# A change to a kernel

A Trainium2 kernel in raw Bass. Each change is traced through the code before it is run; then its result is given, and at the end why.

## The inputs

From the reference program:

~~~python
D_MODEL = 1024
BATCH = 1
SEQ = 512
DEPTH = 2
GRID_W = 64
CTX_LEN = 256
HEAD_DIM = 64
A_HEADS = 8
A_KV_HEADS = 2
B_HEADS = 8
WIN_R = 8
WIN_C = 16
C_HEADS = 4
C_DK = 128
C_DV = 128
CONV_K = 5
CHUNK = 64
Q_BLOCK = 128
D_FF = 4 * D_MODEL
N_BRANCH = 3
ROPE_BASE = 10000.0
EPS = 1e-6
A_Q = A_HEADS * HEAD_DIM
A_KV = A_KV_HEADS * HEAD_DIM
B_W = B_HEADS * HEAD_DIM
C_K = C_HEADS * C_DK
C_V = C_HEADS * C_DV
BRANCH_W = A_Q
IN_SPLITS = (A_Q, A_KV, A_KV, B_W, B_W, B_W, 2 * C_K + C_V, C_V, 2 * C_HEADS, 2 * C_HEADS, N_BRANCH * D_MODEL)
IN_OFFSETS = [int(o) for o in np.cumsum(IN_SPLITS)[:-1]]
N_IN = sum(IN_SPLITS)
F32 = jnp.float32
kernel_name = 'hybrid_dit_gqa_natten_gdelta'
_drawn_inputs = setup_inputs
def setup_inputs(seed: int = 0) -> dict:
    key = jax.random.key(seed)
    ks = jax.random.split(key, 24)
    def nrm(k, shape, scale):
        return scale * jax.random.normal(k, shape, F32)
    def gain(k, shape):
        return 1.0 + 0.02 * jax.random.normal(k, shape, F32)
    dt = jnp.exp(jax.random.uniform(ks[10], (DEPTH, 2, C_HEADS), F32, math.log(1e-3), math.log(1e-1)))
    return {
        'x': nrm(ks[0], (BATCH, SEQ, D_MODEL), 1.0),
        'c': nrm(ks[1], (BATCH, D_MODEL), 1.0),
        'ctx': nrm(ks[2], (BATCH, CTX_LEN, D_MODEL), 1.0),
        'c_ctx': nrm(ks[3], (D_MODEL,), 1.0),
        'w_mod': nrm(ks[4], (DEPTH, D_MODEL, 6 * D_MODEL), 0.5 * D_MODEL ** -0.5),
        'b_mod': nrm(ks[5], (DEPTH, 6 * D_MODEL), 0.01),
        'norm_mix': gain(ks[6], (DEPTH, D_MODEL)),
        'w_in': nrm(ks[7], (DEPTH, D_MODEL, N_IN), D_MODEL ** -0.5),
        'q_norm_a': gain(ks[8], (DEPTH, HEAD_DIM)),
        'k_norm_a': gain(ks[9], (DEPTH, HEAD_DIM)),
        'rpb_b': nrm(ks[11], (DEPTH, B_HEADS, 2 * WIN_R - 1, 2 * WIN_C - 1), 0.1),
        'conv_c': nrm(ks[12], (DEPTH, CONV_K, 2 * C_K + C_V), CONV_K ** -0.5),
        'a_log_c': jnp.log(jax.random.uniform(ks[13], (DEPTH, 2, C_HEADS), F32, 1.0, 16.0)),
        'dt_bias_c': dt + jnp.log(-jnp.expm1(-dt)),
        'o_norm_c': gain(ks[14], (DEPTH, C_DV)),
        'w_branch': nrm(ks[15], (DEPTH, N_BRANCH, BRANCH_W, D_MODEL), BRANCH_W ** -0.5),
        'w_out': nrm(ks[16], (DEPTH, D_MODEL, D_MODEL), D_MODEL ** -0.5),
        'norm_ffn': gain(ks[17], (DEPTH, D_MODEL)),
        'w_ffn1': nrm(ks[18], (DEPTH, D_MODEL, D_FF), D_MODEL ** -0.5),
        'w_ffn2': nrm(ks[19], (DEPTH, D_FF, D_MODEL), D_FF ** -0.5),
        'norm_final': gain(ks[20], (D_MODEL,)),
    }
def setup_inputs(seed=0):
    import zlib
    import numpy as np
    out = dict(_drawn_inputs(seed))
    spreads = {}
    factors = {'b_mod': 2.698,
     'norm_mix': 8.0,
     'q_norm_a': 8.0,
     'k_norm_a': 8.0,
     'rpb_b': 23.861,
     'o_norm_c': 8.0,
     'norm_ffn': 4.414,
     'norm_final': 8.768}
    for name, (base, spread) in spreads.items():
        noise = np.random.default_rng([zlib.crc32(name.encode()), seed]).standard_normal(out[name].shape)
        drawn = base * np.exp(spread * noise) if base else spread * noise
        out[name] = jnp.asarray(drawn.astype(out[name].dtype))
    for name, factor in factors.items():
        out[name] = (out[name] * factor).astype(out[name].dtype)
    return out
~~~

## The kernel

This version passes the check below. Parts that the changes do not touch are left out, as marked.

~~~python
from contextlib import ExitStack
import numpy as np
import concourse.bass as bass
from concourse import mybir
F32 = mybir.dt.float32
F32R = mybir.dt.float32r
ALU = mybir.AluOpType
ACT = mybir.ActivationFunctionType
AX = mybir.AxisListType
P = 128
D = 1024
KC = D // P
LAT, CTX = 512, 256
TOK = LAT + CTX
TT, LT = TOK // P, LAT // P
# ... lines 16 to 53 left out
    pair = (i % HD) // 2
# ... lines 55 to 70 left out
    def mark(self, *key, by=1):
        self.n += by
        self.book[(self.name,) + key] = self.n
        return self.sem, by
    def at(self, *key):
        if self.book["final"]:
            return self.sem, self.book[(self.name,) + key]
        return self.sem, 1
def program(nc, a, out, x_store, skew, bias_rows, z_store, book):
    book["final"] = book.get("final", False)
    with ExitStack() as ctx:
# ... lines 82 to 98 left out
        eps = sb("eps", [P, 2])
# ... lines 100 to 127 left out
        qT, kT = r(0, 4, TOK), r(3072, 4, TOK)
# ... lines 129 to 136 left out
        craw = r(U0, 2, TOK + 8)
        cacc = r(U0 + 2048, 2, TOK + 8)
        csq, crr = r(U0 + 4096, 2, TOK), r(U0 + 6144, 2, TOK)
# ... lines 140 to 147 left out
        gex = sb("gex", [P, TT, 4, 8])
# ... lines 149 to 169 left out
        tiles = ([4, 5, 0, 1, 2, 3], [5, 4, 3, 2, 1, 0])
# ... lines 171 to 173 left out
        later_mods = [(0, cb) for cb in range(4, 12)] + [(1, cb) for cb in range(12)]
        mod_steps = {(4 * n // 3 // 5, 4 * n // 3 % 5): m for n, m in enumerate(later_mods)}
# ... lines 176 to 181 stand in the diff
            return v.unsqueeze(1).to_broadcast([P, C_H, HALF])
        def along(v, n=P):
# ... lines 184 to 196 left out
        act_done, dve_done, pool_done, pe_done = sig("act_done"), sig("dve_done"), sig("pool_done"), sig("pe_done")
# ... lines 198 to 213 left out
        def pair(*key):
            return PS[book.get(("ps",) + key, 0) % 4]
        def free(*key, by=2):
            return ps_free[book.get(("ps",) + key, 0) % 4], by
# ... lines 218 to 301 left out
        def weights(pe, l, name, i=0):
            pe.wait_ge(*pool_done.at("wlo", l, name, i))
            s = where[l, name, i][2] % NSPL
            return slot_view(wh, s, l, name, i), slot_view(wl, s, l, name, i)
# ... lines 306 to 308 left out
        def _(pe):
            turn["n"] = 0
            mm, tr = nc.tensor.matmul, nc.tensor.transpose
            def project(key, w, ntok, rhs=None, kn=KC, m0=0, ready=None, ps=None, done=True):
                (ah, al), (rh, rl) = w, rhs or (hh, hl)
                ps = take(pe, *key)
                for t0, t1 in ((0, LAT), (LAT, TOK))[:1 if ntok == LAT else 2]:
                    for k in range(kn):
                        if ready and t0 == 0:
                            pe.wait_ge(*ready(k))
                        ahk, alk = ah[:, k, m0:m0 + P], al[:, k, m0:m0 + P]
                        mm(ps[:, t0:t1], ahk, rh[:, k, t0:t1], start=(k == 0), stop=False)
                        mm(ps[:, t0:t1], ahk, rl[:, k, t0:t1], start=False, stop=False)
                        last = mm(ps[:, t0:t1], alk, rh[:, k, t0:t1], start=False, stop=(k == kn - 1))
                last.then_inc(*filled(*key))
# ... lines 324 to 435 left out
            def delta_decays(l, s, d):
                pe.wait_ge(*pool_done.at("R", l, s, d))
# ... lines 438 to 452 left out
            def delta_keys(l, s):
                key_products(take(pe, "G", l, s), kT, l, s).then_inc(*filled("G", l, s))
            def delta_queries(l, s):
                key_products(take(pe, "Q", l, s), qT, l, s).then_inc(*filled("Q", l, s))
# ... lines 457 to 462 left out
            def norm(l, which, ntok):
                ps = take(pe, "ss", l, which)
                for k in range(KC):
                    pe.wait_ge(*act_done.at("sq", l, which, k))
                    for t0, t1 in ((0, LAT), (LAT, TOK))[:1 if ntok == LAT else 2]:
                        last = mm(ps[:, t0:t1], ones, sq_n[:, k % 2, t0:t1], start=(k == 0), stop=(k == KC - 1))
# ... lines 469 to 472 left out
            for l in range(DEPTH):
# ... lines 474 to 492 left out
                else:
                    norm(l, "mix", TOK)
# ... lines 495 to 501 stand in the diff
                        gate_project(l, p - 12)
                    if p == 1:
                        project(("baT", l), weights(pe, l, "ba"), TOK)
                        slot_read(l, "ba", 0, "baT", l)
                    if p == 2:
                        pe.wait_ge(*read("baT", l))
                        ps = take(pe, "ba", l)
# ... lines 509 to 515 stand in the diff
                            b = 32 * t
                            mm(ps[:, b:b + 4], cst[:, C_UI:C_UI + P], gt[:, t, 0:4], start=True, stop=True)
                            mm(ps[:, b + 4:b + 8], cst[:, C_LI:C_LI + P], gt[:, t, 4:8], start=True, stop=True)
# ... lines 519 to 523 left out
                        last.then_inc(*filled("gc", l))
                    if p >= 3 and c_order[p - 3] < 8:
# ... lines 526 to 532 stand in the diff
                        turn_values(("ktok", l, p - 5), kT[:, p - 5, :], dve_done.at("l2", l, p - 1), ktok)
                    if 6 <= p < 10:
                        turn_values(("vtok", l, p - 6), vT4[:, p - 6, :], act_done.at("silu", l, p + 2), vtok)
                gate_project(l, 3)
                pe.wait_ge(*read("ktok", l, 3))
# ... lines 538 to 544 stand in the diff
                    for i in range(5):
                        for d in range(2):
# ... lines 547 to 566 left out
                    for d in range(2):
                        pe.wait_ge(*pool_done.at("kbe", l, s, d))
# ... lines 569 to 579 left out
                    for c in range(2):
# ... lines 581 to 586 left out
                        for d in range(2):
                            pe.wait_ge(*pool_done.at("vb", l, s, d))
# ... lines 589 to 601 left out
                        out_wanted = want_out(l, tiles[0][s])
                        o = [so[d][rows[d], 512:1024] for d in range(2)]
                        if out_wanted:
                            for d in range(2):
                                pe.wait_ge(*pool_done.at("qd", l, s, d))
                            for h in range(C_H):
# ... lines 608 to 615 stand in the diff
                        for h in range(C_H):
                            for d in range(2):
# ... lines 618 to 623 left out
                        if out_wanted:
                            for d in range(2):
                                pe.wait_ge(*pool_done.at("AQ", l, s, d))
# ... lines 627 to 632 left out
                for m in range(4):
                    project(("qk", l, m), weights(pe, l, "qa", m), TOK if l == 0 else LAT)
# ... lines 635 to 642 left out
                for m in range(2):
                    project(("qk", l, 4 + m), weights(pe, l, "ka", m), TOK)
                    slot_read(l, "ka", m, "qk", l, 4 + m)
                project(("vaT", l), weights(pe, l, "va"), TOK)
                slot_read(l, "va", 0, "vaT", l)
                turn_values(("va", l), vraw[:, 0, :], read("vaT", l), va)
                for j in range(6):
# ... lines 650 to 652 left out
                    for t0, t1 in ((0, LAT), (LAT, TOK))[:1 if n == LAT else 2]:
                        last = mm(ps[:, t0:t1], blk, asq[:, t0:t1], start=True, stop=True)
# ... lines 655 to 703 left out
        def attention_scalar(eng, l):
            work = att_pairs(l)
            for p in range(len(work) + 2):
                if p < len(work):
                    br, hp, t = work[p]
                    n = key_tiles(br, t) * P
                    for u in range(2):
# ... lines 711 to 716 left out
                        nc.scalar.activation(prob[br][p % 2][:, u, 0:n], score_ps(l, p)[u][:, 0:n], ACT.Exp,
                                             bias=stat[:, sl, 0:1], accum_out=stat[:, sl, 1:2])\
# ... lines 719 to 738 left out
        def _(sp):
# ... lines 740 to 743 left out
            for n, (l, name, i, kn, pieces, _) in enumerate(slots):
# ... lines 745 to 753 left out
                if n >= NRAW:
                    before = slots[n - NRAW][:3]
                    if slots[n - NRAW][5]:
                        sp.wait_ge(*pool_done.at("wlo", *before))
# ... lines 758 to 773 left out
        def _(act):
            A = nc.scalar.activation
            def norm(l, which, ntok):
                for k in range(KC):
# ... lines 778 to 784 left out
                    A(sq_n[:, k % 2, 0:ntok], xT[:, k, 0:ntok], ACT.Square).then_inc(*act_done.mark("sq", l, which, k))
                act.wait_ge(*full("ss", l, which))
                act.wait_ge(*dve_done.at("eps"))
# ... lines 788 to 793 left out
                for k in range(KC):
                    if which == "fin":
                        act.wait_ge(*pool_done.at("hx", l, which, k))
                        A(fin_T[:, k, 0:ntok], ht[:, k % 3, 0:ntok], ACT.Copy, scale=pcols[:, 0, k:k + 1])\
                            .then_inc(*act_done.mark("fin", k))
                    else:
                        act.wait_ge(*dve_done.at("aff", l, which, k))
                        A(hh[:, k, 0:ntok], ht[:, k % 3, 0:ntok], ACT.Copy).then_inc(*act_done.mark("hhi", l, which, k))
            sent = [0]
            def high(l, name, i=0, ahead=2, cap=None):
                last = where[l, name, i][2] + ahead
                last = min(last, len(order) - 1 if cap is None else where[cap][2])
                while sent[0] <= last:
# ... lines 807 to 812 left out
                    A(slot_view(wh, n % NSPL, *slot), w, ACT.Copy).then_inc(*act_done.mark("whi", *slot))
# ... lines 814 to 818 left out
            A(ccol[:, :, 0:2].rearrange("p k c -> p c k"), craw_c[:, :, :], ACT.Silu).then_inc(*act_done.mark("ccol"))
            for l in range(DEPTH):
                nt = TOK if l == 0 else LAT
                if l == 0:
                    for t in range(TT):
                        act.wait_ge(*full("x", t))
                        A(xT[:, :, t * P:t * P + P], pair("x", t)[:, :].rearrange("p (k n) -> p k n", k=KC), ACT.Copy)\
# ... lines 826 to 839 left out
                def silu_gate(l, m):
                    high(l, "z", m, cap=(l, "z", 3))
                    act.wait_ge(*full("z", l, m))
                    A(z_early[:, m, 0:nt], pair("z", l, m)[:, 0:nt], ACT.Silu).then_inc(*free("z", l, m))
                act.wait_ge(*dve_done.at("craw0", l))
                for p in range(15):
                    if p < 12:
                        j = c_order[p]
                        high(l, "c", j, cap=(l, "z", 3))
                        act.wait_ge(*full("c", l, j))
# ... lines 850 to 863 stand in the diff
                    if p == 2:
                        decays(l)
                    if 2 <= p < 14 and c_order[p - 2] < 8:
                        j = c_order[p - 2]
# ... lines 868 to 880 stand in the diff
                silu_gate(l, 3)
                for m in range(4):
# ... lines 883 to 886 left out
                A(gex[:, :, 2:4, :].rearrange("p t a b -> p t (a b)"), gcs[:, :, 16:32], ACT.Exp)\
                    .then_inc(*act_done.mark("gex2", l))
                act.wait_ge(*dve_done.at("gdiff", l))
                A(gex[:, :, 1, :], gtmp[:, :, :], ACT.Exp).then_inc(*act_done.mark("gex1", l))
                def delta_decays(l, s, d):
# ... lines 892 to 894 left out
                    A(flat(wbuf[d]), flat(wbuf[d]), ACT.Exp, scale=-1.0).then_inc(*act_done.mark("W", l, s, d))
# ... lines 896 to 898 left out
                def delta_queries(l, s):
                    if s == 0:
                        act.wait_ge(*z_saved.at(l))
                    act.wait_ge(*full("Q", l, s))
                    for d in range(2):
                        if s:
                            act.wait_ge(*full("so", l, 2 * s - 1, d))
                        A(flat(aqbuf[d]), pair("Q", l, s)[:, 512 * d:512 * d + 256], ACT.Copy)\
                            .then_inc(*free("Q", l, s, by=1))
                def delta_turned(l, s):
                    act.wait_ge(*full("AT", l, s))
                    for d in range(2):
                        A(flat(tbuf[d]), pair("AT", l, s)[:, 512 * d:512 * d + 256], ACT.Copy)\
                            .then_inc(*free("AT", l, s, by=1))
# ... lines 913 to 919 stand in the diff
                            act.wait_ge(*full("pw", l, s, d, i))
                            if i == 0:
                                act.wait_ge(*dve_done.at("A", l, s, d))
                            A(flat(power(d, i)[2]), pair("pw", l, s, d, i)[:, 0:256], ACT.Copy)\
                                .then_inc(*free("pw", l, s, d, i, by=1 if i < 4 else 2))
                    for d in range(2):
                        act.wait_ge(*full("kcd", l, s, d))
                        A(cdbuf[d].rearrange("p c h n -> p c (h n)"),
                          pair("kcd", l, s, d)[:, :].rearrange("p (c n) -> p c n", c=2)[:, :, 0:256], ACT.Copy, scale=-1.0)\
# ... lines 929 to 932 left out
                    for c in range(2):
                        for d in range(2):
                            n, lo = 2 * s + c, 64 * (c if d == 0 else 1 - c)
                            act.wait_ge(*full("vn", l, n))
                            A(flat(vnbuf[d])[lo:lo + 64, :], pair("vn", l, n)[lo:lo + 64, 512 * d:512 * d + 512], ACT.Copy)\
                                .then_inc(*free("vn", l, n, by=1))
                            if s == TT - 1 and 2 * c + d < 3:
# ... lines 940 to 946 stand in the diff
                    act.wait_ge(*full("qk", l, j))
                    A(qk[:, j, 0:n], pair("qk", l, j)[:, 0:n], ACT.Copy).then_inc(*free("qk", l, j))
                    if j == 1:
                        act.wait_ge(*dve_done.at("oss", l))
                        A(small[:, 0:24], small[:, 0:24], ACT.Sqrt, scale=1.0 / P, bias=eps[:, 0:1])\
# ... lines 952 to 954 left out
                A(vraw[:, 0, :], pair("vaT", l)[:, 0:TOK], ACT.Copy).then_inc(*free("vaT", l))
                act.wait_ge(*full("va", l))
                A(flat(va), pair("va", l)[:, 0:TOK], ACT.Copy).then_inc(*free("va", l))
                act.wait_ge(*read("va", l))
                for j in range(6):
# ... lines 960 to 962 left out
                    A(asq[:, 0:n], qk[:, j, 0:n], ACT.Square).then_inc(*act_done.mark("asq", l, j))
                    act.wait_ge(*full("ass", l, j))
                    A(arr[:, 0:n], pair("ass", l, j)[:, 0:n], ACT.Sqrt, scale=1.0 if j < 4 else 1.0 / HD,
                      bias=eps[:, 1:2] if j < 4 else eps[:, 0:1])\
                        .then_inc(*free("ass", l, j))
                    for x in (2 * j, 2 * j + 1):
# ... lines 969 to 971 left out
                        if x < 8:
                            act.wait_ge(*full(name, l, m))
                            dst, sc = (qB, kB)[x // 4][:, m, :], (SCALE, 1.0)[x // 4]
                            A(windowed(dst[:, 0:LAT]),
                              pair(name, l, m)[:, 0:LAT].rearrange("p (r g c) -> p r g c", r=8, g=8), ACT.Copy, scale=sc)\
                                .then_inc(*free(name, l, m, by=2 if n == LAT else 1))
                            if n == TOK:
                                A(dst[:, LAT:TOK], pair(name, l, m)[:, LAT:TOK], ACT.Copy, scale=sc)\
                                    .then_inc(*free(name, l, m, by=1))
                        else:
# ... lines 982 to 984 left out
                            A(windowed(vraw[:, m % 2, 0:LAT]),
                              pair("vbT", l, m)[:, 0:LAT].rearrange("p (r g c) -> p r g c", r=8, g=8), ACT.Copy)\
                                .then_inc(*free("vbT", l, m, by=1))
                            A(vraw[:, m % 2, LAT:TOK], pair("vbT", l, m)[:, LAT:TOK], ACT.Copy)\
                                .then_inc(*free("vbT", l, m, by=1))
                attention_scalar(act, l)
                def branch_high(l, n, k):
                    A(ohi[n][:, k, 0:nt], (oA, oB, oC)[n][:, k, 0:nt], ACT.Copy).then_inc(*act_done.mark("ohi", l, n, k))
# ... lines 993 to 1003 left out
                for k in range(KC):
                    act.wait_ge(*dve_done.at("merge", l, 23))
                    A(hh[:, k, 0:nt], mT[:, k, 0:nt], ACT.Copy).then_inc(*act_done.mark("mhi", l, k))
# ... lines 1007 to 1009 left out
                for j in range(FF // P):
# ... lines 1011 to 1019 left out
                    A(fh[:, j // GF % 2, j % GF, 0:nt], f, ACT.Copy).then_inc(*act_done.mark("fhi", l, j))
# ... lines 1021 to 1026 left out
            for t in range(LT):
                act.wait_ge(*full("fin", t))
                A(r(16384 + 1024 * t, 1024), pair("fin", t)[:, :], ACT.Copy).then_inc(*free("fin", t))
        @block.vector
        def _(dve):
            V = nc.vector
            def inverse_root(l, which, ntok):
                dve.wait_ge(*read("ss", l, which))
                V.reciprocal(rs_n[:, 0:ntok], rs_n[:, 0:ntok]).then_inc(*dve_done.mark("rs", l, which))
            def norm(l, which, ntok):
# ... lines 1037 to 1041 left out
                for k in range(KC + 1):
                    if k < KC:
                        dve.wait_ge(*pool_done.at("hx", l, which, k))
# ... lines 1045 to 1055 left out
            def attention(l):
                work = att_pairs(l)
                for p in range(len(work) + 2):
                    if p < len(work):
# ... lines 1060 to 1062 left out
                        for u in range(2):
                            ps, sl = score_ps(l, p)[u], 2 * (p % 4) + u
                            if br == "B" and t < LT:
                                h = 2 * hp + u
                                dve.wait_ge(*pool_done.at("E", l, h))
                                V.tensor_tensor(ps[:, 0:256], ps[:, 0:256], ebias[:, h % 4, (1, 0, 0, 2)[t], :], ALU.add)\
                                    .then_inc(*dve_done.mark("bias", l, p, u))
                                dve.wait_ge(*dve_done.at("bias", l, p, u))
                            V.tensor_reduce(stat[:, sl, 0:1], ps[:, 0:n], AX.X, ALU.max, negate=True)\
                                .then_inc(*dve_done.mark("max", l, p, u))
                    if 1 <= p <= len(work):
                        sums = stat[:, 2 * ((p - 1) % 4):2 * ((p - 1) % 4) + 2, 1:2]
                        dve.wait_ge(*act_done.at("exp", l, p - 1, 1))
                        V.reciprocal(sums, sums).then_inc(*dve_done.mark("rsum", l, p - 1))
                    if p >= 2:
# ... lines 1078 to 1084 left out
                        V.tensor_tensor(o, ps, inv, ALU.mult).then_inc(*dve_done.mark("o", l, p - 2))
# ... lines 1086 to 1110 left out
            def norm_gain(l, w):
                dve.wait_ge(*read("modT", l, 6 * w + 3))
                V.scalar_tensor_tensor(out=gains[:, l, w, :, :], in0=modcs[:, l, 24 * w + 8:24 * w + 16, :], scalar=1.0,
                                       in1=along(pcols[:, l, R_MIX + 8 * w:R_MIX + 8 * w + 8], 2),
                                       op0=ALU.add, op1=ALU.mult).then_inc(*dve_done.mark("gain", l, w))
            V.memset(eps[:, 0:1], EPS)
            V.memset(eps[:, 1:2], HD * EPS).then_inc(*dve_done.mark("eps"))
            V.memset(ccol[:, :, :], 0.0).then_inc(*dve_done.mark("ccol0"))
            for l in range(DEPTH):
                nt = TOK if l == 0 else LAT
                pcol, modc = pcols[:, l, :], modcs[:, l, :, :]
                if l == 0:
# ... lines 1123 to 1129 left out
                        modulation(0, cb)
                        modulation_columns(0, cb)
# ... lines 1132 to 1138 stand in the diff
                    V.tensor_tensor(gt[:, :, :], pair("ba", l)[:, 0:96].rearrange("p (t n) -> p t n", t=TT)[:, :, 8:16],
                                    abc[:, 1, :].unsqueeze(1).to_broadcast([P, TT, 8]), ALU.add)\
                        .then_inc(*free("ba", l, by=1))
                    dve.wait_ge(*read("ba", l))
                    V.scalar_tensor_tensor(out=gtmp[:, :, :], in0=gt[:, :, :], scalar=-1.0, in1=gt[:, :, :],
                                           op0=ALU.mult, op1=ALU.max).then_inc(*dve_done.mark("absa", l))
# ... lines 1145 to 1151 left out
                    V.scalar_tensor_tensor(out=gt[:, :, :], in0=gt[:, :, :], scalar=-1.0,
                                           in1=abc[:, 0, :].unsqueeze(1).to_broadcast([P, TT, 8]),
                                           op0=ALU.mult, op1=ALU.mult).then_inc(*dve_done.mark("g", l))
                    V.tensor_scalar(nbeta[:, :, :], bg[:, :, 0:8], -1.0, None, ALU.mult)\
# ... lines 1156 to 1158 left out
                V.memset(craw[:, :, :], 0.0).then_inc(*dve_done.mark("craw0", l))
                for p in range(15):
                    if p < 12:
                        j = c_order[p]
# ... lines 1163 to 1168 stand in the diff
                                ins = V.tensor_scalar(cacc[:, j % 2, 0:W], craw[:, j % 2, 0:W], tap, None, ALU.mult)
                            else:
                                dve.wait_ge(*dve_done.at("tap", l, j, q - 1))
                                ins = V.scalar_tensor_tensor(out=cacc[:, j % 2, 0:W], in0=craw[:, j % 2, q:q + W],
                                                             scalar=tap, in1=cacc[:, j % 2, 0:W], op0=ALU.mult, op1=ALU.add)
# ... lines 1174 to 1191 stand in the diff
                            dve.wait_ge(*full(name, l, m))
                            V.tensor_copy(dst[:, :, m * P:m * P + P],
# ... lines 1194 to 1199 left out
                V.tensor_tensor(gex[:, :, 0, :], gex[:, :, 0, :], bg[:, :, 0:8], ALU.mult)\
                    .then_inc(*dve_done.mark("gb", l))
                dve.wait_ge(*z_saved.at(l))
                V.memset(state[:, 0, :, :], 0.0).then_inc(*dve_done.mark("S0", l))
                seen = set()
# ... lines 1205 to 1211 stand in the diff
                def delta_keys(l, s, d):
                    dve.wait_ge(*act_done.at("W", l, s, d))
                    dve.wait_ge(*full("G", l, s))
                    V.tensor_tensor(flat(pbuf[d]), pair("G", l, s)[:, 512 * d:512 * d + 256], flat(wbuf[d]), ALU.mult)\
                        .then_inc(*free("G", l, s, by=1))
                    dve.wait_ge(*(read if d else read_first)("G", l, s))
                    dve.wait_ge(*pool_done.at("MB", l, s, d))
                    V.tensor_tensor(pbuf[d], pbuf[d], p2buf[d], ALU.mult).then_inc(*dve_done.mark("A", l, s, d))
# ... lines 1220 to 1227 left out
                for d in range(2):
                    delta_keys(l, 0, d)
                for s in range(TT):
# ... lines 1231 to 1251 left out
                    for c in range(2):
# ... lines 1253 to 1257 left out
                        for d in range(2):
                            dve.wait_ge(*(pe_done.at("S", l, n, d, 0) if out_wanted else full("so", l, n, d)))
                            dve.wait_ge(*pool_done.at("Sdec", l, n, d))
# ... lines 1261 to 1281 left out
                dve.wait_ge(*pool_done.at("osq", l))
# ... lines 1283 to 1285 left out
                V.reciprocal(small[:, 32:32 + 4 * to], small[:, 0:4 * to]).then_inc(*dve_done.mark("orr", l))
                dve.wait_ge(*dve_done.at("orr", l))
                ov = Otok[:, 0:to, :].rearrange("p t (h n) -> p (t h) n", h=C_H)
                V.tensor_tensor(ov, ov, along(small[:, 32:32 + 4 * to]), ALU.mult).then_inc(*dve_done.mark("onrm", l))
                for t in range(to):
# ... lines 1291 to 1293 left out
                    V.scalar_tensor_tensor(out=oC[:, :, t * P:t * P + P],
                                           in0=pair("oT", l, t)[:, 0:512].rearrange("p (h n) -> p h n", h=C_H),
                                           scalar=pcol[:, R_ONORM:R_ONORM + 1], in1=siluz[:, :, t * P:t * P + P],
                                           op0=ALU.mult, op1=ALU.mult).then_inc(*free("oT", l, t))
                for j in range(6):
                    n = TOK if j >= 4 else nt
                    dve.wait_ge(*read("ass", l, j))
                    V.reciprocal(arr[:, 0:n], arr[:, 0:n]).then_inc(*dve_done.mark("arr", l, j))
                    dve.wait_ge(*dve_done.at("arr", l, j))
                    g = pcol[:, (R_QN if j < 4 else R_KN):(R_QN if j < 4 else R_KN) + 1]
                    V.scalar_tensor_tensor(out=qk[:, j, 0:n], in0=qk[:, j, 0:n], scalar=g, in1=arr[:, 0:n],
                                           op0=ALU.mult, op1=ALU.mult).then_inc(*dve_done.mark("qkn", l, j))
# ... lines 1306 to 1308 left out
                    dve.wait_ge(*pool_done.at("cos", l, j))
# ... lines 1310 to 1328 left out
                for x in range(24):
# ... lines 1330 to 1333 left out
                    V.tensor_tensor(g if n else acc, pair("br", l, x)[:, 0:nt], g, ALU.mult).then_inc(*free("br", l, x))
# ... lines 1335 to 1345 left out
                def residual(key, j, gate):
                    dve.wait_ge(*full(*key))
                    sp_ = spans(nt)
                    for t0, t1, c in sp_:
                        V.scalar_tensor_tensor(out=xT[:, j, t0:t1], in0=pair(*key)[:, t0:t1],
                                               scalar=modc[:, gate + j, c:c + 1], in1=xT[:, j, t0:t1],
                                               op0=ALU.mult, op1=ALU.add).then_inc(*free(*key, by=2 // len(sp_)))
# ... lines 1353 to 1356 left out
                for g in range(NG + 1):
                    if g < NG:
                        for j in range(GF * g, GF * g + GF):
                            f = ftmp[:, j % 2, 0:nt]
                            dve.wait_ge(*read("ff1", l, j))
                            V.tensor_tensor(f, f, f, ALU.mult).then_inc(*dve_done.mark("fsq", l, j))
# ... lines 1363 to 1374 left out
        def _(pool):
# ... lines 1376 to 1401 left out
            def split(l, name, i=0):
# ... lines 1403 to 1405 left out
                G.tensor_tensor(slot_view(wl, n % NSPL, l, name, i), w,
                                slot_view(wh, n % NSPL, l, name, i).bitcast(F32), ALU.subtract)\
                    .then_inc(*pool_done.mark("wlo", l, name, i))
            def normed(l, which, ntok, ks=range(KC)):
                pool.wait_ge(*dve_done.at("rs", l, which))
                for k in ks:
                    if k >= 3:
                        pool.wait_ge(*(act_done.at("fin", k - 3) if which == "fin" else dve_done.at("h", l, which, k - 3)))
                    G.tensor_tensor(ht[:, k % 3, 0:ntok], xT[:, k, 0:ntok], rs_n[:, 0:ntok], ALU.mult)\
                        .then_inc(*pool_done.mark("hx", l, which, k))
            for l in range(DEPTH):
                load_params(l)
            for l in range(DEPTH):
# ... lines 1419 to 1431 left out
                pool.wait_ge(*pool_done.at("hx", l, "mix", KC - 1))
# ... lines 1433 to 1449 left out
                def delta_masks(l, s, d):
                    t = tiles[d][s]
# ... lines 1452 to 1457 left out
                    G.tensor_tensor(rbuf[d], over_heads(masks[m_cum[d]]), along(gt[:, t, 4 * d:4 * d + 4], HALF), ALU.mult)\
                        .then_inc(*pool_done.mark("R", l, s, d))
                def delta_betas(l, s, d):
                    t = tiles[d][s]
                    if s:
                        pool.wait_ge(*full("X", l, s - 1, d, 4))
                    G.tensor_tensor(p2buf[d], over_heads(masks[m_strict[d]]), along(nbeta[:, t, 4 * d:4 * d + 4], HALF),
                                    ALU.mult).then_inc(*pool_done.mark("MB", l, s, d))
                def delta_queries(l, s, d):
                    t = tiles[d][s]
                    pool.wait_ge(*read("bc", l, s, d))
                    G.tensor_tensor(qdbuf[s % 2][d], qT[:, :, t * P:t * P + P].rearrange("p h (c n) -> p c h n", c=2),
                                    qdbuf[s % 2][d], ALU.mult).then_inc(*pool_done.mark("qd", l, s, d))
                    pool.wait_ge(*read("Q", l, s))
                    pool.wait_ge(*act_done.at("W", l, s, d))
                    G.tensor_tensor(aqbuf[d], aqbuf[d], wbuf[d], ALU.mult).then_inc(*pool_done.mark("QW", l, s, d))
                    pool.wait_ge(*pool_done.at("QW", l, s, d))
                    G.tensor_tensor(aqbuf[d], aqbuf[d], over_heads(masks[m_aq[d]]), ALU.mult)\
                        .then_inc(*pool_done.mark("AQ", l, s, d))
                def delta_keys(l, s, d):
                    t = tiles[d][s]
                    if s == 0:
                        pool.wait_ge(*read("vtok", l, 3))
                        pool.wait_ge(*read("ktok", l, 3))
                        pool.wait_ge(*dve_done.at("gb", l))
                        pool.wait_ge(*z_saved.at(l))
                    if s:
                        pool.wait_ge(*full("so", l, 2 * s - 1, d))
                    G.tensor_tensor(kbuf[d], ktok[:, t, :].rearrange("p (h n) -> p h n", h=C_H),
                                    along(gex[:, t, 0, 4 * d:4 * d + 4]), ALU.mult)\
                        .then_inc(*pool_done.mark("kbe", l, s, d))
                    G.tensor_tensor(vbbuf[d], vtok[:, t, :].rearrange("p (h n) -> p h n", h=C_H),
                                    along(bg[:, t, 4 * d:4 * d + 4]), ALU.mult).then_inc(*pool_done.mark("vb", l, s, d))
                def state_decay(l, s, c):
                    for d in range(2):
# ... lines 1493 to 1498 stand in the diff
                            .then_inc(*pool_done.mark("Sdec", l, n, d))
                for d in range(2):
                    delta_masks(l, 0, d)
# ... lines 1502 to 1509 stand in the diff
                        for d in range(2):
                            delta_masks(l, s + 1, d)
                    state_decay(l, s, 0)
                    for d in range(2):
                        t = tiles[d][s]
                        pool.wait_ge(*full("kcd", l, s, d))
                        pool.wait_ge(*act_done.at("gex1", l))
                        G.tensor_tensor(kbuf[d], ktok[:, t, :].rearrange("p (h n) -> p h n", h=C_H),
                                        along(gex[:, t, 1, 4 * d:4 * d + 4]), ALU.mult)\
                            .then_inc(*pool_done.mark("kd", l, s, d))
# ... lines 1520 to 1534 left out
                G.tensor_tensor(osq[:, 0:to, :], Otok[:, 0:to, :], Otok[:, 0:to, :], ALU.mult)\
                    .then_inc(*pool_done.mark("osq", l))
# ... lines 1537 to 1542 left out
                for j in range(6):
# ... lines 1544 to 1546 left out
                    G.tensor_tensor(rtmp[:, 1, :], qk[:, j, 0:LAT], cst[:, C_COS:C_COS + LAT], ALU.mult)\
                        .then_inc(*pool_done.mark("cos", l, j))
# ... lines 1549 to 1555 left out
                def bias_load(h):
                    if h >= 2:
                        pool.wait_ge(*pool_done.at("E", l, h - 2))
# ... lines 1559 to 1561 left out
                def bias(h):
                    pool.wait_ge(*e_in[h % 2].at(l, h))
                    if h >= 4:
                        pool.wait_ge(*dve_done.at("bias", l, na + per * (h // 2 - 2) + LT - 1, h % 2))
# ... lines 1566 to 1571 left out
                    ins.then_inc(*pool_done.mark("E", l, h))
                pool.wait_ge(*skewed.at("rows"))
                for p in range(len(work)):
                    br, hp, t = work[p]
                    if p == na - 1:
# ... lines 1577 to 1579 left out
                        G.memset(eraw[:, :, :, :], 0.0).then_inc(*pool_done.mark("eraw0", l))
                        pool.wait_ge(*pool_done.at("eraw0", l))
# ... lines 1582 to 1630 left out
~~~

## The check

Each version is built for the chip and then run in the instruction-level simulator with its race detector on. The run must end, and the outputs must be finite and agree with the reference within bounds. A version can fail by a data race, a semaphore race, a deadlock, NaN or inf, wrong values, a read of memory that it has not written, or a refusal by the build. The simulator fills memory that was never written with NaN and refuses most reads of bytes that still belong to an earlier tile.

## Change 1, to the kernel above

~~~diff
--- before.py
+++ after.py
@@ -176,6 +176,8 @@
         m_cum, m_strict, m_aq = ("UI", "LI"), ("LS", "US"), ("UI", "LI")
         def want_out(l, t):
             return l == 0 or t < LT
+        def conv_cols(l, j):
+            return TOK if l == 0 or j >= 4 else LAT
         def flat(v):
             return v.rearrange("p a b -> p (a b)")
         def over_heads(v):
@@ -495,7 +497,7 @@
                 for p in range(15):
                     if p < 12:
                         j = c_order[p]
-                        project(("c", l, j), weights(pe, l, "c", j), TOK,
+                        project(("c", l, j), weights(pe, l, "c", j), conv_cols(l, j),
                                 ready=(lambda k: dve_done.at("h", l, "mix", k)) if p == 0 else None)
                         slot_read(l, "c", j, "c", l, j)
                     else:
@@ -509,7 +511,7 @@
                         for t in range(TT):
                             last = tr(ps[:, 16 * t:16 * t + 16], baT[0:16, t * P:t * P + P], ident[0:16, 0:16])
                         last.then_inc(*filled("ba", l))
-                    if p == 4:
+                    if p == 6:
                         pe.wait_ge(*dve_done.at("g", l))
                         ps = take(pe, "gc", l)
                         for t in range(TT):
@@ -526,7 +528,7 @@
                         j = c_order[p - 3]
                         pe.wait_ge(*act_done.at("csq", l, j))
                         ps = take(pe, "css", l, j)
-                        for t0, t1 in ((0, LAT), (LAT, TOK)):
+                        for t0, t1 in ((0, LAT), (LAT, TOK))[:1 if conv_cols(l, j) == LAT else 2]:
                             last = mm(ps[:, t0:t1], ones, csq[:, j % 2, t0:t1], start=True, stop=True)
                         last.then_inc(*filled("css", l, j))
                     if 5 <= p < 9:
@@ -538,7 +540,8 @@
                 for d in range(2):
                     delta_decays(l, 0, d)
                 delta_keys(l, 0)
-                delta_queries(l, 0)
+                if want_out(l, tiles[0][0]):
+                    delta_queries(l, 0)
                 delta_turned(l, 0)
                 for s in range(TT):
                     turned = None
@@ -608,8 +611,10 @@
                                 for d in range(2):
                                     mm(o[d][:, h * P:h * P + P], qdbuf[s % 2][d][:, chunk[d], h, :], S[:, 4 * d + h, :],
                                        start=(h == 0), stop=False)
-                        if s + 1 < TT:
-                            (delta_keys, delta_queries)[c](l, s + 1)
+                        if c == 0 and s + 1 < TT:
+                            delta_keys(l, s + 1)
+                        if c == 1 and s + 1 < TT and want_out(l, tiles[0][s + 1]):
+                            delta_queries(l, s + 1)
                         pe.wait_ge(*read("vn", l, n))
                         for d in range(2):
                             pe.wait_ge(*pool_done.at("kd", l, s, d))
@@ -850,14 +855,21 @@
                         if p >= 2:
                             act.wait_ge(*dve_done.at("conv", l, c_order[p - 2]))
                         ps = pair("c", l, j)
-                        A(craw[:, j % 2, 2:2 + LAT], ps[:, 0:LAT], ACT.Copy).then_inc(*free("c", l, j, by=1))
-                        A(craw[:, j % 2, LAT + 6:TOK + 6], ps[:, LAT:TOK], ACT.Copy).then_inc(*free("c", l, j, by=1))
+                        if conv_cols(l, j) == LAT:
+                            A(craw[:, j % 2, 2:2 + LAT], ps[:, 0:LAT], ACT.Copy).then_inc(*free("c", l, j))
+                        else:
+                            A(craw[:, j % 2, 2:2 + LAT], ps[:, 0:LAT], ACT.Copy).then_inc(*free("c", l, j, by=1))
+                            A(craw[:, j % 2, LAT + 6:TOK + 6], ps[:, LAT:TOK], ACT.Copy).then_inc(*free("c", l, j, by=1))
                     if 1 <= p < 13:
                         j = c_order[p - 1]
                         act.wait_ge(*dve_done.at("conv", l, j))
                         o = (qT, kT, vT4)[j // 4][:, j % 4, :]
-                        A(o[:, 0:LAT], cacc[:, j % 2, 0:LAT], ACT.Silu).then_inc(*act_done.mark("silu0", l, j))
-                        A(o[:, LAT:TOK], cacc[:, j % 2, LAT + 4:TOK + 4], ACT.Silu).then_inc(*act_done.mark("silu", l, j))
+                        if conv_cols(l, j) == LAT:
+                            A(o[:, 0:LAT], cacc[:, j % 2, 0:LAT], ACT.Silu).then_inc(*act_done.mark("silu", l, j))
+                        else:
+                            A(o[:, 0:LAT], cacc[:, j % 2, 0:LAT], ACT.Silu).then_inc(*act_done.mark("silu0", l, j))
+                            A(o[:, LAT:TOK], cacc[:, j % 2, LAT + 4:TOK + 4], ACT.Silu)\
+                                .then_inc(*act_done.mark("silu", l, j))
                     if p == 1:
                         act.wait_ge(*full("baT", l))
                         A(baT[0:16, :], pair("baT", l)[0:16, 0:TOK], ACT.Copy).then_inc(*free("baT", l))
@@ -868,13 +880,16 @@
                         act.wait_ge(*act_done.at("silu", l, j))
                         if j not in (0, 1, 4, 5):
                             act.wait_ge(*full("css", l, j - 2))
-                        A(csq[:, j % 2, :], (qT, kT)[j // 4][:, j % 4, :], ACT.Square).then_inc(*act_done.mark("csq", l, j))
+                        n = conv_cols(l, j)
+                        A(csq[:, j % 2, 0:n], (qT, kT)[j // 4][:, j % 4, 0:n], ACT.Square)\
+                            .then_inc(*act_done.mark("csq", l, j))
                     if p >= 3 and c_order[p - 3] < 8:
                         j = c_order[p - 3]
                         act.wait_ge(*full("css", l, j))
                         if j not in (4, 5):
                             act.wait_ge(*dve_done.at("l2", l, c_order[c_order.index(j) - 2] if j > 5 or j in (2, 3) else 6 + j))
-                        A(crr[:, j % 2, :], pair("css", l, j)[:, 0:TOK], ACT.Sqrt, bias=eps[:, 0:1])\
+                        n = conv_cols(l, j)
+                        A(crr[:, j % 2, 0:n], pair("css", l, j)[:, 0:n], ACT.Sqrt, bias=eps[:, 0:1])\
                             .then_inc(*free("css", l, j))
                     if p >= 12:
                         silu_gate(l, p - 12)
@@ -913,7 +928,8 @@
                 for d in range(2):
                     delta_decays(l, 0, d)
                 delta_turned(l, 0)
-                delta_queries(l, 0)
+                if want_out(l, tiles[0][0]):
+                    delta_queries(l, 0)
                 for s in range(TT):
                     for i in range(5):
                         for d in range(2):
@@ -940,7 +956,8 @@
                                 high(l, "qa", 2 * c + d, ahead=0)
                     if s + 1 < TT:
                         delta_turned(l, s + 1)
-                        delta_queries(l, s + 1)
+                        if want_out(l, tiles[0][s + 1]):
+                            delta_queries(l, s + 1)
                 for j in range(6):
                     n = TOK if j >= 4 else nt
                     high(l, *(("qa", j) if j < 4 else ("ka", j - 4)))
@@ -1132,7 +1149,6 @@
                     params(1)
                     norm_gain(0, 0)
                 norm(l, "mix", TOK)
-                W = TOK + 4
                 def decays(l):
                     dve.wait_ge(*read_first("ba", l))
                     dve.wait_ge(*abc_in.at(l))
@@ -1163,6 +1179,7 @@
                         dve.wait_ge(*read("c", l, j))
                         if p >= 2:
                             dve.wait_ge(*act_done.at("silu", l, c_order[p - 2]))
+                        W = conv_cols(l, j) if conv_cols(l, j) == LAT else TOK + 4
                         for q in range(CONV):
                             tap = pcol[:, R_CONV + 12 * q + j:R_CONV + 12 * q + j + 1]
                             if q == 0:
@@ -1174,18 +1191,19 @@
                             ins.then_inc(*dve_done.mark(*(("tap", l, j, q) if q < CONV - 1 else ("conv", l, j))))
                     if p == 2:
                         decays(l)
-                    if p == 5:
+                    if p == 6:
                         dve.wait_ge(*full("gc", l))
                         V.tensor_copy(gcs[:, :, :], pair("gc", l)[:, 0:32 * TT].rearrange("p (t n) -> p t n", t=TT))\
                             .then_inc(*free("gc", l))
                     if p >= 3 and c_order[p - 3] < 8:
                         j = c_order[p - 3]
-                        x = (qT, kT)[j // 4][:, j % 4, :]
+                        n = conv_cols(l, j)
+                        x = (qT, kT)[j // 4][:, j % 4, 0:n]
                         dve.wait_ge(*read("css", l, j))
-                        V.reciprocal(crr[:, j % 2, :], crr[:, j % 2, :]).then_inc(*dve_done.mark("crr", l, j))
+                        V.reciprocal(crr[:, j % 2, 0:n], crr[:, j % 2, 0:n]).then_inc(*dve_done.mark("crr", l, j))
                         dve.wait_ge(*dve_done.at("crr", l, j))
                         V.scalar_tensor_tensor(out=x, in0=x, scalar=float(P) ** -0.5 if j < 4 else 1.0,
-                                               in1=crr[:, j % 2, :], op0=ALU.mult, op1=ALU.mult)\
+                                               in1=crr[:, j % 2, 0:n], op0=ALU.mult, op1=ALU.mult)\
                             .then_inc(*dve_done.mark("l2", l, j))
                     for name, dst, m in (("ktok", ktok, p - 5), ("vtok", vtok, p - 6)):
                         if 0 <= m < 4:
@@ -1205,7 +1223,7 @@
                 def delta_decays(l, s, d):
                     dve.wait_ge(*full("bc", l, s, d))
                     if s:
-                        dve.wait_ge(*pool_done.at("QW", l, s - 1, d))
+                        dve.wait_ge(*(pool_done.at("QW", l, s - 1, d) if want_out(l, tiles[0][s - 1]) else dve_done.at("A", l, s - 1, d)))
                     V.tensor_tensor(wbuf[d], pair("bc", l, s, d)[:, 256:512].rearrange("p (h n) -> p h n", h=C_H),
                                     along(gcs[:, tiles[d][s], 4 * d:4 * d + 4], HALF), ALU.subtract)\
                         .then_inc(*free("bc", l, s, d, by=1))
@@ -1493,6 +1511,8 @@
                         t, cc, n = tiles[d][s], (c if d == 0 else 1 - c), 2 * s + c
                         if n:
                             pool.wait_ge(*full("so", l, n - 1, d))
+                        else:
+                            pool.wait_ge(*act_done.at("gex2", l))
                         pool.wait_ge(*(read_first("so", l, n - 1, d) if n else dve_done.at("S0", l)))
                         G.tensor_tensor(state[:, (n + 1) % 2, 4 * d:4 * d + 4, :], state[:, n % 2, 4 * d:4 * d + 4, :],
                                         along(gex[:, t, 2 + cc, 4 * d:4 * d + 4]), ALU.mult)\
@@ -1502,8 +1522,9 @@
                 for d in range(2):
                     delta_betas(l, 0, d)
                 for s in range(TT):
-                    for d in range(2):
-                        delta_queries(l, s, d)
+                    if want_out(l, tiles[0][s]):
+                        for d in range(2):
+                            delta_queries(l, s, d)
                     for d in range(2):
                         delta_keys(l, s, d)
                     if s + 1 < TT:
~~~

### Trace

**Step 1. Hunks in order.**
- `conv_cols(l, j)` is new: 768 columns, except 512 when `l == 1` and `j < 4`.
- PE: `project` for "c" uses that width. The "gc" product moves from p 4 to p 6. "css" may run only its first half. "Q" for a step is conditional on `want_out(l, tiles[0][s])`, in the prologue and at c == 1.
- ACT: one craw copy that frees by 2, one silu, and shortened csq and crr, for narrow j. `delta_queries` is conditional.
- DVE: `W` is set per j. The gcs copy moves from p 5 to p 6. crr and x are sliced. The wbuf overwrite waits on "A" where "QW" is gone.
- Pool: `state_decay` waits on "gex2" at n = 0. `delta_queries` is conditional.

**Step 2. Which steps lose Q, and do both directions agree?**
`tiles` is ([4,5,0,1,2,3], [5,4,3,2,1,0]). For l = 1, s = 0 gives tiles 4 and 5, s = 1 gives 5 and 4, and s = 2 to 5 stay within 0..3. Testing only `tiles[0]` is therefore right for both d. For l = 0 nothing is skipped. PE consumes "qd" and "AQ" only under `out_wanted = want_out(l, tiles[0][s])`, the same predicate. ACT, PE and Pool skip the same two steps.

**Step 3. Narrow convolution, l = 1, j = 0.**
Does the convolution read stale context? craw holds latents at 2..513, a zero gap at 514..517, and context from 518. With W = 512, tap q reads q..q+511, so the last tap reads 4..515. Columns 514 and 515 are zero from `V.memset(craw[:, :, :], 0.0)`, and no copy writes them. Old context from another j starts at 518 and is never reached. cacc 0..511 is written by tap 0 and read by the silu over 0:LAT. The values equal the former latent values.

**Step 4. Counts on the narrow path.**
`free("c", l, j)` defaults to by=2 and replaces two increments of 1. DVE waits `read("c", l, j)`, the full release. `last` in `project` is the k = 7 matmul of the first span, so "filled" still increments once. "silu0" disappears for narrow j; the printed waits use only "silu", which is still marked. "tap" and "conv" marks are unchanged.

**Step 5. Normalisation.**
csq 0:512 is written, the single matmul reads 0:512, and Sqrt, reciprocal and scale all use 0:n. Column 512 onward of that PSUM pair is not read. The context columns of qT in layer 1 are not refreshed. Their readers are `key_products(..., qT, l, s)` and Pool's `qT[:, :, t * P:t * P + P]`, and both run only for t in 0..3. No stale column reaches a result.

**Step 6. The move of gc, as a possible deadlock.**
The waits (`l2` at p-1, `silu` at p+2, the `6 + j` case) fit c_order 4..11 then 0..3; its definition is left out. Printed PE takes from p = 4, taking `take` to rotate over four pairs: c4, css1, c5, css2, ktok0, c6, gc, css3, ktok1, vtok0, c7.
- gc reuses c5's pair, released by ACT at p = 5.
- css3 follows css2, released by ACT at p = 5. ktok1 follows ktok0, released by DVE at p = 5.
- vtok0 follows c6. ACT releases c6 at p = 6 after conv of c_order[4], done by DVE at p = 4.
- c7 follows gc. DVE copies gc at p = 6 after conv of c6, which needs ACT's craw copy and the silu of c_order[4], both earlier.

DVE's "g" comes from `decays` at p = 2. Every dependence points backwards. The readers of gcs printed come after the p loop on ACT and DVE.

**Step 7. Does removing Q takes make PE wait differently?**
Each take after a removed Q now reuses a pair one place older in the former list. PE would already have had to wait for that pair's release, so nothing stronger is demanded. Both Q users (PE fill, ACT release) vanish together, and the book is recomputed.

**Step 8. wbuf, l = 1, s = 1.**
DVE overwrites wbuf[d]. Readers at s = 0 are ACT's in-place Abs and Exp, DVE's `flat(wbuf[d])` product, and formerly Pool's QW. "A" at (1, 0, d) is marked after the product, and the product waits "W". So the wait on "A" covers the remaining readers. At s = 2 the guard is "A" at s = 1. At s = 3, `want_out(1, tiles[0][2])` is true and the QW wait returns. The key exists in each case.

**Step 9. What Pool lost.**
Its s = 0 queries waited on "W", which ACT marks after gex2 and gex1.
- `state_decay` reads `gex[:, t, 2 + cc, ...]`; the new wait on "gex2" covers n = 0, and n = 1 follows in Pool's order.
- The kd product keeps `act_done.at("gex1", l)`.
- kbe keeps "gb", "ktok", "vtok" and z_saved. "gb" comes after DVE's last l2, so conv scratch is finished even if these buffers overlap it.
- "Sdec" at n = 0 keeps "S0".
- rbuf at s + 1 was also preceded by `read("bc", l, s, d)`. The waits before that write (lines 1452 to 1457) are left out, so this is not decided in print.

gex2 does not depend on Pool's state decay, so the new wait adds no cycle.

**Step 10. What ACT lost.**
For l = 1, `act.wait_ge(*z_saved.at(l))` at s == 0 is skipped. Could power buffers overwrite z_early while it is being saved? Before the first `power(d, i)` copy ACT does `act.wait_ge(*dve_done.at("A", l, s, d))`. DVE waited z_saved before S0, ahead of "A", so the order carries over. The first aqbuf write in layer 1 is at s = 2, behind `full("so", l, 3, d)`, whose PE matmuls follow Pool's "vb", itself after z_saved.

**Step 11. qdbuf without Pool's multiply.**
For l = 1, s = 0 and 1, its contents are simply unused. The next fill, at s = 2, faces no reader from s = 0, and Pool multiplies it before "qd" at s = 2. The fill's own waits are in lines left out. DVE's pbuf write at s = 1 still waits `full("G", l, s)`, issued on PE after the s = 0 power products.

**Step 12. Legality.**
The new slices stay fp32, start where the old ones did, and stay within one bank per matmul. No allocation is added.

**Step 13. Weighing.**
No certain fault was found. The riskiest access is Pool's read of gex at n = 0, closed by `pool.wait_ge(*act_done.at("gex2", l))`; next is the wbuf overwrite, closed by the wait on "A". The remaining doubt is a race through rbuf or qdbuf whose guards are not printed. The forecast is a pass.

Verdict before the run: it passes the check (chance of passing: 84 in 100).

### Result

The version passed the check. It also gave the right result on a Trainium2 chip.

## Why change 1 passed

A near version failed with a data race:

~~~text
RaceCondition: Single-core race (core 0)
READ(gex) without proper synchronization with prior op WRITE(gex) which is Activation instruction #899, but this READ is only synchronized with Activation instructions through #898.
Prior Instruction I-24348 : ACT Activation out=[dt.float32@gex_set+16:[[192, 128], [32, 6], [1, 16]]] in=[dt.float32@gcs_set+16:[[192, 128], [32, 6], [1, 16]], 0, 1, 0] func=ActivationFunctionType.Exp  update:S[act_done]++1
[cut]
~~~

From that version to this one:

~~~diff
--- before.py
+++ after.py
@@ -1224,6 +1224,5 @@
                     dve.wait_ge(*full("bc", l, s, d))
                     if s:
-                        last_read = "QW" if want_out(l, tiles[0][s - 1]) else None
-                        dve.wait_ge(*(pool_done.at("QW", l, s - 1, d) if last_read else dve_done.at("A", l, s - 1, d)))
+                        dve.wait_ge(*(pool_done.at("QW", l, s - 1, d) if want_out(l, tiles[0][s - 1]) else dve_done.at("A", l, s - 1, d)))
                     V.tensor_tensor(wbuf[d], pair("bc", l, s, d)[:, 256:512].rearrange("p (h n) -> p h n", h=C_H),
                                     along(gcs[:, tiles[d][s], 4 * d:4 * d + 4], HALF), ALU.subtract)\
@@ -1513,4 +1512,6 @@
                         if n:
                             pool.wait_ge(*full("so", l, n - 1, d))
+                        else:
+                            pool.wait_ge(*act_done.at("gex2", l))
                         pool.wait_ge(*(read_first("so", l, n - 1, d) if n else dve_done.at("S0", l)))
                         G.tensor_tensor(state[:, (n + 1) % 2, 4 * d:4 * d + 4, :], state[:, n % 2, 4 * d:4 * d + 4, :],
~~~

Skipping steps whose output layer 1 does not want removes waits as well as work. Before the change, Pool ran `delta_queries(l, 0, d)` ahead of `state_decay(l, 0, 0)` in both layers. Its `pool.wait_ge(*act_done.at("W", l, s, d))` came after "gex2" and "gex1" in ACT's marks, so it also covered the `gex` read. In layer 1, step 0 uses tiles 4 and 5, so that call is gone.

Without the new line, the only wait inside `state_decay` at n = 0 is `dve_done.at("S0", l)`. DVE marks it after "gb", which works on `gex[:, :, 0, :]`, so it shows nothing about the later ACT write of `gex[:, :, 2:4, :]`. `state_decay` reads `gex[:, t, 2 + cc, ...]`. The added `pool.wait_ge(*act_done.at("gex2", l))` supplies the order, and n = 1 follows it on Pool.

The near version lacks that line. Its message names the WRITE as ACT #899, an Exp with `gex_set+16` as output and `gcs_set+16` as input, and says the READ is ordered only through #898. That WRITE is the "gex2" activation. The READ is cut, so `state_decay` at n = 0 in layer 1 is the likely one. The other hunk between the versions only rewrites the same choice of wait. The deciding rule, from the message and the code, is that a cross-engine read must be ordered after its write, here by a wait reaching the writer's mark.

The trace in hindsight. The forecast was right. Step 9 decided it: it saw that "W" had ordered Pool behind gex2 and gex1, and closed the n = 0 read with the new wait. Steps 8 and 10 did the same for wbuf and z_saved.

Step 7 is false in "Each take after a removed Q now reuses a pair one place older": with four pairs, only the four takes that follow a removed Q do; later ones keep their former predecessor.

Step 6 rested on left-out `take` and `c_order`. The doubts over rbuf (step 9) and qdbuf (step 11) rested on left-out waits; the clean run settles them for the race detector, and the chip run showed a right result.

To carry over. When a change skips work for some steps, list each wait inside the skipped call and find what later reads and writes on that engine it also covered through a cumulative semaphore; each must still be ordered after the earlier access, for example by a remaining or an added wait that reaches that access's mark, directly or through another engine's waits.
